# Two-layer hybrid of sliding-window attention with sinks and gated linear recurrence

A Trainium2 kernel in Tile, and a series of changes to it. Each change is traced through the code, then its result is given.

The kernel runs two layers over 512 tokens; each layer projects the normalised input slab by slab, runs 16 attention heads and 8 recurrence heads, and projects back with a residual add. Weight pieces arrive by DMA, are split into a high and a low F32R part by `w_conv`, and `mm3` adds three products per step into a `pj` bank. `merge` interleaves, in code order, the projection steps with `att_stream` or with a pair of `hgrn` generators, whose intermediate products use the rotating `sc` and `ac` banks. `hgrn` assembles a masked intra-chunk matrix in `A`, from 4-token groups up through levels 4 to 64, with `copy_predicated` and copies, and carries state between 128-token chunks. Semaphores come from the tracked accesses of each tile, slots are reused after the last access of the earlier tile, and `pin` keeps the small TensorE work in code order.

## The inputs

The reference program's inputs, by name, type and shape:

~~~text
x: float32 [1, 512, 1024]
w_in: float32 [2, 1024, 6400]
w_out: float32 [2, 2048, 1024]
g_pre: float32 [2, 1024]
g_post: float32 [2, 1024]
lb_param: float32 [2, 1024]
g_head: float32 [2, 128]
sinks: float32 [2, 16]
~~~

## The kernel

This version passes the check below.

~~~python
from collections import deque
from contextlib import ExitStack
import numpy as np
import concourse.bass as bass
import concourse.tile as tile
from concourse import mybir
from concourse._compat import with_exitstack
F32 = mybir.dt.float32
F32R = mybir.dt.float32r
U8 = mybir.dt.uint8
AF = mybir.ActivationFunctionType
ALU = mybir.AluOpType
AX = mybir.AxisListType
D_MODEL = 1024
SEQ = 512
DEPTH = 2
NT = SEQ // 128
KT = D_MODEL // 128
HEADS = 8
ATT_HEADS = 16
SCALE = 1.0 / np.sqrt(64.0)
EPS = 1e-6
NEG = -1e30
FLOOR = 1e-20
NSLAB = 12
QA, IV, FQ, ZA, ZH = 0, 2, 4, 8, 10
W_BUFS = 9
RAW_BUFS = 3
HG_N = 28
VLAG = 4
DEFER = 18
PJ, SC = 3, 3
LEAD = 4
POOL_SLABS = (QA,)
FB = 8
QB = 4
TB = {"s": 3, "a": 2, "b": 2, "u": 1, "z0": 2, "z1": 1}
def merge(*streams):
    live = [[g, 0.0, float(total)] for g, total in streams]
    while live:
        s = min(live, key=lambda e: e[1] / e[2])
        try:
            s[1] += next(s[0]) or 1.0
        except StopIteration:
            live.remove(s)
def chain(*gens):
    for g in gens:
        yield from g
def pair(a, b):
    gens = [a, b]
    while gens:
        for g in list(gens):
            try:
                yield next(g)
            except StopIteration:
                gens.remove(g)
def drain(g):
    for _ in g:
        pass
@with_exitstack
def hybrid_kernel(ctx: ExitStack, tc: tile.TileContext, x, wkv, win, wout, g_pre, g_post, lbp, ghead, sinks,
                  ident_c, cos_f, sin_f, cos_t, sin_t, masks_c, out):
    nc = tc.nc
    P = 128
    const = ctx.enter_context(tc.tile_pool(name="const", bufs=1))
    wp = ctx.enter_context(tc.tile_pool(name="wp", bufs=W_BUFS))
    hp = ctx.enter_context(tc.tile_pool(name="hp", bufs=1))
    big = ctx.enter_context(tc.tile_pool(name="big", bufs=1))
    tp = ctx.enter_context(tc.tile_pool(name="tp", bufs=2))
    sm = ctx.enter_context(tc.tile_pool(name="sm", bufs=4))
    ps = ctx.enter_context(tc.tile_pool(name="ps", bufs=2, space=bass.MemoryType.PSUM))
    dr = ctx.enter_context(tc.tile_pool(name="dr", bufs=1, space=bass.MemoryType.DRAM))
    def pin(ins):
        return tc.keep_in_program_order(ins)
    def pj():
        return ps.tile([P, 512], F32, tag="pj", name="pj", bufs=PJ)
    def sc():
        return ps.tile([P, 512], F32, tag="sc", name="sc", bufs=SC)
    def ac():
        return ps.tile([P, 512], F32, tag="ac", name="ac", bufs=8 - PJ - SC)
    def tmp(tag, dt=F32, n=1):
        t = tp.tile([P, n, 512] if n > 1 else [P, 512], dt, tag=tag, name=tag, bufs=TB[tag])
        return t
    def const_tile(src, shape, dt, name):
        t = const.tile(shape, dt, name=name)
        nc.sync.dma_start(t, src)
        return t
    x_mid = dr.tile([SEQ, D_MODEL], F32, name="x_mid")
    pieces = []
    slab_first = {}
    def plan(key, srcs):
        slab_first[key] = (len(pieces), len(srcs))
        pieces.extend(srcs)
    def plan_in(l, s):
        plan(("in", l, s), [win[l, s, k * P:(k + 1) * P, :] for k in range(KT)])
    def plan_out(l, part):
        base = {"h0": 0, "h1": 4, "a0": 8, "a1": 12}[part]
        plan(("out", l, part), [wout[l, ch, (base + k) * P:(base + k + 1) * P, :] for ch in range(2) for k in range(4)])
    ORDER = ["kv", QA, QA + 1, IV, IV + 1, FQ, ZA, FQ + 1, "a0", FQ + 2, ZA + 1, FQ + 3, "a1", ZH, "h0", ZH + 1, "h1"]
    plan_order = [(l, s) for l in range(DEPTH) for s in ORDER]
    for l in range(1, DEPTH):
        i = plan_order.index((l, "kv"))
        plan_order.insert(i - 1, plan_order.pop(i))
    for l, s in plan_order:
        if s == "kv":
            plan(("kv", l), [wkv[l, 2 * k * P:2 * (k + 1) * P, :].rearrange("(a p) c -> p a c", a=2) for k in range(KT // 2)])
        elif isinstance(s, int):
            plan_in(l, s)
        else:
            plan_out(l, s)
    on_pool = set()
    for key, (first, n) in slab_first.items():
        if key[0] == "kv" or key[2] in POOL_SLABS:
            on_pool.update(range(first, first + n))
    kv_pieces = {slab_first["kv", l][0] + j: l for l in range(DEPTH) for j in range(KT // 2)}
    kv_room = {0}
    ahead = {("kv", l): sum(slab_first["out", l - 1, "h1"]) for l in range(1, DEPTH)}
    for l in range(DEPTH - 1):
        ahead["out", l, "h1"] = sum(slab_first["out", l, "h1"]) - KT - LEAD
    raws = {}
    conv = {}
    state = {"raw": 0, "conv": 0}
    def w_load(n):
        while state["raw"] < min(n, len(pieces)):
            i = state["raw"]
            src = pieces[i]
            t = wp.tile([P, 512], F32, tag="raw", name="raw", bufs=RAW_BUFS)
            nc.sync.dma_start(t.rearrange("p (a c) -> p a c", a=2) if len(src.shape) == 3 else t, src)
            raws[i] = t
            state["raw"] += 1
    def w_conv(n):
        w_load(n)
        while state["conv"] < min(n, len(pieces)):
            i = state["conv"]
            if i in kv_pieces and kv_pieces[i] not in kv_room:
                return
            w_load(i + RAW_BUFS)
            v = raws.pop(i)
            if i in kv_pieces:
                hi, lo = (big.tile([P, 512], F32R, tag="v", name="wkv", bufs=8) for _ in range(2))
            else:
                hi = wp.tile([P, 512], F32R, tag="whi", name="whi")
                lo = wp.tile([P, 512], F32R, tag="wlo", name="wlo")
            nc.scalar.copy(hi, v)
            (nc.gpsimd if i in on_pool and i % 2 else nc.vector).tensor_tensor(lo, v, hi.bitcast(F32), op=ALU.subtract)
            conv[i] = (hi, lo)
            state["conv"] += 1
    def mm3(o, sta, mov, start, stop):
        nc.tensor.matmul(o, lhsT=sta[1], rhs=mov[0], start=start, stop=False)
        nc.tensor.matmul(o, lhsT=sta[0], rhs=mov[1], start=False, stop=False)
        nc.tensor.matmul(o, lhsT=sta[0], rhs=mov[0], start=False, stop=stop)
    waiting = []
    emitted = set()
    def later(steps, key, fn):
        waiting.append([steps, key, fn])
    def run_first():
        _, key, fn = waiting.pop(0)
        fn()
        emitted.add(key)
    def ensure(key):
        while key not in emitted:
            run_first()
    class Unit:
        def __init__(self, key, ks, sta, mov, evac, needs, ncol):
            self.key, self.ks, self.sta, self.mov, self.evac, self.needs, self.ncol = key, list(ks), sta, mov, evac, needs, ncol
            self.i = 0
    units, active, turn, slab_steps, slab_done = deque(), [], [0], {}, {}
    def enqueue(key, specs, ncol=512):
        for ks, sta, mov, evac, needs in specs:
            units.append(Unit(key, ks, sta, mov, evac, needs, ncol))
            slab_steps[key] = slab_steps.get(key, 0) + len(units[-1].ks)
            slab_done.setdefault(key, 0)
    def step():
        if not active or (len(active) == 1 and units and 2 * (len(active[0].ks) - active[0].i) <= len(active[0].ks)):
            u = units.popleft()
            first, n = slab_first[u.key]
            w_conv(first + n)
            u.w = [conv[first + j] for j in range(n)]
            for key in u.needs:
                ensure(key)
            u.o = pj()[:, 0:u.ncol]
            active.append(u)
        u = active[turn[0] % len(active)]
        turn[0] += 1
        k = u.ks[u.i]
        mm3(u.o, u.sta(k, u.w), u.mov(k, u.w), u.i == 0, u.i == len(u.ks) - 1)
        u.i += 1
        for e in waiting:
            e[0] -= 1
        while waiting and waiting[0][0] <= 0:
            run_first()
        slab_done[u.key] += 1
        first, n = slab_first[u.key]
        w_conv(ahead.get(u.key, first + n) + slab_done[u.key] * KT // slab_steps[u.key] + LEAD)
        if u.i == len(u.ks):
            active.remove(u)
            u.evac(u.o)
    def remaining(key):
        return sum(len(u.ks) - u.i for u in list(active) + list(units) if slab_first[u.key][0] <= slab_first[key][0])
    def through(key):
        while slab_done[key] < slab_steps[key]:
            step()
            yield 1.0
    def until(cond):
        while not cond():
            step()
    def proj_tok(key, ops, ncol, evac, need):
        if ncol == 512:
            mov = lambda k, w: w[k]
        else:
            mov = lambda k, w: tuple(t[:, (k % 2) * ncol:(k % 2 + 1) * ncol] for t in w[k // 2])
        enqueue(key, [(range(KT), lambda k, w, tt=tt: ops(k, tt), mov, lambda o, tt=tt: evac(tt, o), [need + (tt,)])
                      for tt in range(NT)], ncol)
    def proj_feat(key, l, evac):
        enqueue(key, [(range(KT), lambda k, w, m=m: (w[k][0][:, m * P:(m + 1) * P], w[k][1][:, m * P:(m + 1) * P]),
                       lambda k, w: (hT[l][0][:, k, :], hT[l][1][:, k, :]), lambda o, m=m: evac(m, o),
                       [("h", l, tt) for tt in range(NT)]) for m in range(4)])
    hT = {}
    def split_psum(hi, lo, src):
        nc.scalar.copy(hi, src)
        nc.vector.tensor_tensor(lo, src, hi.bitcast(F32), op=ALU.subtract)
    def rstd_of(ss, n, width, tagname):
        t = sm.tile([P, n], F32, tag=tagname, name=tagname)
        nc.gpsimd.tensor_scalar(t, ss, 1.0 / width, EPS, op0=ALU.mult, op1=ALU.add)
        r = sm.tile([P, n], F32, tag=tagname + "r", name=tagname + "r")
        nc.gpsimd.tensor_tensor(r, t, mhalf[:, 0:n], op=ALU.pow)
        return r
    def rstd2(ss):
        t = sm.tile([P, 1], F32, tag="s1", name="s1")
        nc.vector.scalar_tensor_tensor(t, ss[:, 0:1], EPS, ss[:, 1:2], op0=ALU.add, op1=ALU.add)
        r = sm.tile([P, 1], F32, tag="r1", name="r1")
        nc.gpsimd.tensor_tensor(r, t, mhalf[:, 0:1], op=ALU.pow)
        return r
    def halves(tag):
        t = tmp(tag, n=2)
        return [t[:, 0], t[:, 1]]
    def load_g(g):
        t = halves("b")
        for c in range(2):
            nc.sync.dma_start(t[c], g[c * 512:(c + 1) * 512].partition_broadcast(P))
        return t
    def pre_norm(tt, xt, g, hT, key, defer=0):
        ss = sm.tile([P, 2], F32, tag="ss", name="ss")
        xn2 = big.tile([P, 2, 512], F32, tag="q", name="xn", bufs=QB)
        for c in range(2):
            junk = tmp("u")
            nc.scalar.activation(junk, xt[c], AF.Square, scale=1.0 / 32.0, accum_out=ss[:, c:c + 1])
        r = rstd2(ss)
        for c in range(2):
            xn = xn2[:, c]
            nc.vector.scalar_tensor_tensor(xn, xt[c], r, g[c], op0=ALU.mult, op1=ALU.mult)
            def rest(c=c, xn=xn):
                o = sc()
                for j in range(4):
                    pin(nc.tensor.transpose(o[:, j * P:(j + 1) * P], xn[:, j * P:(j + 1) * P], ident))
                ov = o.rearrange("p (k t) -> p k t", k=4)
                sl = (slice(None), slice(4 * c, 4 * c + 4), slice(tt * P, (tt + 1) * P))
                split_psum(hT[0][sl], hT[1][sl], ov)
            later(defer, key if c == 1 else None, rest)
            if not defer:
                run_first()
    def new_hT():
        return (hp.tile([P, KT, SEQ], F32R, tag="hhi", name="hhi"), hp.tile([P, KT, SEQ], F32R, tag="hlo", name="hlo"))
    def layer(l, last):
        hops = lambda k, tt: tuple(t[:, k, tt * P:(tt + 1) * P] for t in hT[l])
        kst, vst, rot, oa = [], [], [], []
        def kv_evac(tt, o):
            if tt == 0:
                for _ in range(2):
                    kst.append([big.tile([P, 512], F32R, tag="fk", name="kst", bufs=FB) for _ in range(2)])
                    vst.append(big.tile([P, NT, P], F32R, tag="fk", name="vst", bufs=FB))
                rot.append(big.tile([P, 2, 512], F32, tag="q", name="cs", bufs=QB))
                nc.sync.dma_start(rot[0][:, 0], cos_f)
                nc.sync.dma_start(rot[0][:, 1], sin_f)
            rk = tmp("s")
            raw = rk[:, 0:256]
            nc.scalar.copy(raw, o)
            k4 = raw[:, 0:128].rearrange("p (v d) -> p v d", v=2)
            x1, x2 = k4[:, :, 0:32], k4[:, :, 32:64]
            cb = kcos[:, tt, :].unsqueeze(1).broadcast_to([P, 2, 32])
            sb = ksin[:, tt, :].unsqueeze(1).broadcast_to([P, 2, 32])
            kk = rk[:, 256:512].rearrange("p (v d) -> p v d", v=2)
            m = sm.tile([P, 4, 2, 32], F32, tag="km", name="km", bufs=1)
            nc.vector.tensor_tensor(m[:, 0], x1, cb, op=ALU.mult)
            nc.vector.tensor_tensor(m[:, 1], x2, sb, op=ALU.mult)
            nc.vector.tensor_tensor(m[:, 2], x2, cb, op=ALU.mult)
            nc.vector.tensor_tensor(m[:, 3], x1, sb, op=ALU.mult)
            nc.vector.tensor_tensor(kk[:, :, 0:32], m[:, 0], m[:, 1], op=ALU.subtract)
            nc.vector.tensor_tensor(kk[:, :, 32:64], m[:, 2], m[:, 3], op=ALU.add)
            nc.scalar.copy(kk[:, :, 64:128], kk[:, :, 0:64])
            def rest():
                kt = sc()
                ts_ = slice(tt * P, (tt + 1) * P)
                for v in range(2):
                    pin(nc.tensor.transpose(kt[:, v * P:(v + 1) * P], kk[:, v, :], ident))
                for v in range(2):
                    split_psum(kst[v][0][:, ts_], kst[v][1][:, ts_], kt[:, v * P:(v + 1) * P])
            later(16, ("k", l, tt), rest)
            for v in range(2):
                vr = raw[:, 128 + 64 * v:192 + 64 * v]
                nc.scalar.copy(vst[v][:, tt, 0:64], vr)
                nc.vector.tensor_tensor(vst[v][:, tt, 64:128], vr, vst[v][:, tt, 0:64].bitcast(F32), op=ALU.subtract)
        qs = {}
        def qa_stream(s):
            hold = {}
            def evac(m, o):
                cosf, sinf = rot[0][:, 0], rot[0][:, 1]
                if m % 2 == 0:
                    hold["a"] = a = big.tile([P, 2, 512], F32, tag="oy", name="rot", bufs=6)
                    nc.vector.tensor_tensor(a[:, 0], o, cosf, op=ALU.mult)
                    nc.vector.tensor_tensor(a[:, 1], o, sinf, op=ALU.mult)
                    return
                g = 2 * s + m // 2
                a = hold["a"]
                b = big.tile([P, 2, 512], F32, tag="oy", name="rot", bufs=6)
                nc.vector.tensor_tensor(b[:, 0], o, sinf, op=ALU.mult)
                nc.vector.tensor_tensor(b[:, 1], o, cosf, op=ALU.mult)
                stack = dr.tile([2, 2, P, 512], F32, tag="stack", name="stack", bufs=4)
                nc.gpsimd.tensor_tensor(a[:, 0], a[:, 0], b[:, 0], op=ALU.subtract)
                nc.gpsimd.tensor_tensor(b[:, 1], b[:, 1], a[:, 1], op=ALU.add)
                for r, h in ((a[:, 0], b[:, 0]), (b[:, 1], a[:, 1])):
                    nc.scalar.copy(h.bitcast(F32R), r)
                    nc.vector.tensor_tensor(r.bitcast(F32R), r, h, op=ALU.subtract)
                for j, t in ((0, a), (1, b)):
                    nc.sync.dma_start(stack[j].rearrange("i p t -> p i t"), t)
                st = big.tile([P, 4, 512], F32R, tag="b8", name="qs", bufs=2)
                for row, j, i in ((0, 1, 0), (32, 0, 1), (64, 0, 0), (96, 1, 1)):
                    nc.sync.dma_start(st[row:row + 32].bitcast(F32), stack[j, i].rearrange("(h p) t -> p h t", h=4))
                qs[g] = st
            proj_feat(("in", l, QA + s), l, evac)
        am4 = amask.unsqueeze(1).broadcast_to([P, 4, P])
        am2 = amask.unsqueeze(1).broadcast_to([P, 2, P])
        def att_scores(g, n):
            v = g // 2
            q = qs[g]
            hs = slice(4 * g, 4 * g + 4)
            t_ = slice(n * P, (n + 1) * P)
            mx_ = sm.tile([P, 4], F32, tag="mx", name="mx")
            cur = []
            if n == 0:
                S = sc()
                for h in range(4):
                    for p in range(2):
                        pin(nc.tensor.matmul(S[:, h * P:(h + 1) * P], lhsT=q[:, h, t_], rhs=kst[v][p][:, 0:P],
                                         start=(h == 0 and p == 0), stop=(h == 3 and p == 1)))
                Sv = S.rearrange("p (h s) -> p h s", h=4)
                nc.vector.copy_predicated(Sv, am4, neg.unsqueeze(2).broadcast_to([P, 4, P]))
                nc.vector.tensor_reduce(mx_, Sv, axis=AX.X, op=ALU.max)
                cur = [Sv[:, h, :] for h in range(4)]
            else:
                for hp_ in range(2):
                    S = sc()
                    for h in range(2):
                        for p in range(2):
                            pin(nc.tensor.matmul(S[:, h * 256:(h + 1) * 256], lhsT=q[:, 2 * hp_ + h, t_],
                                             rhs=kst[v][p][:, (n - 1) * P:(n + 1) * P],
                                             start=(h == 0 and p == 0), stop=(h == 1 and p == 1)))
                    Sv = S.rearrange("p (h s) -> p h s", h=2)
                    nc.vector.copy_predicated(Sv[:, :, P:2 * P], am2, Sv[:, :, 0:P])
                    nc.vector.tensor_reduce(mx_[:, 2 * hp_:2 * hp_ + 2], Sv[:, :, P:2 * P], axis=AX.X, op=ALU.max)
                    cur += [Sv[:, h, P:2 * P] for h in range(2)]
            negm = sm.tile([P, 4], F32, tag="negm", name="negm")
            nc.vector.scalar_tensor_tensor(negm, mx_, -SCALE, nsnk[:, l, hs], op0=ALU.mult, op1=ALU.min)
            ds_ = sm.tile([P, 4], F32, tag="ds", name="ds")
            nc.vector.tensor_tensor(ds_, snk[:, l, hs], negm, op=ALU.add)
            pt = tmp("s")
            sums = sm.tile([P, 4], F32, tag="sums", name="sums")
            for h in range(4):
                nc.scalar.activation(pt[:, h * P:(h + 1) * P], cur[h], AF.Exp, bias=negm[:, h:h + 1], scale=SCALE,
                                     accum_out=sums[:, h:h + 1])
            es = sm.tile([P, 4], F32, tag="es", name="es")
            nc.scalar.activation(es, ds_, AF.Exp)
            nc.vector.tensor_tensor(sums, sums, es, op=ALU.add)
            nc.vector.reciprocal(sums, sums)
            pv = pt.rearrange("p (h s) -> p h s", h=4)
            nc.gpsimd.tensor_tensor(pv, pv, sums.unsqueeze(2).broadcast_to([P, 4, P]), op=ALU.mult)
            return pt
        def att_transpose(g, n, pt, odd):
            T = sc()
            for h in range(4):
                pin(nc.tensor.transpose(T[:, h * P:(h + 1) * P], pt[:, h * P:(h + 1) * P], ident))
            tt_ = tmp("a", F32R, 2)
            split_psum(tt_[:, 0], tt_[:, 1], T)
            if n == 0:
                return [(n, tt_[:, 0]), (n, tt_[:, 1])]
            terms = []
            for which in range(2):
                if which == 0:
                    d = big.tile([P, 2, 512], F32R, tag="oy", name="pcur", bufs=6) if odd else tmp("b", F32R, 2)
                else:
                    d = big.tile([P, 2, 512], F32R, tag="q", name="pprev", bufs=QB)
                sg = -1 if which == 0 else 1
                nc.gpsimd.affine_select(out=d.rearrange("p a (h t) -> p (a h) t", h=4),
                                        in_=tt_.bitcast(F32).rearrange("p a (h t) -> p (a h) t", h=4),
                                        pattern=[[0, 8], [-sg, P]], compare_op=ALU.is_ge, fill=0.0,
                                        base=-which, channel_multiplier=sg)
                terms += [(n - which, d[:, 0]), (n - which, d[:, 1])]
            return terms
        def att_value(g, n, terms):
            v = g // 2
            t_ = slice(n * P, (n + 1) * P)
            if g == len(oa):
                oa.append(big.tile([P, 2, 512], F32, tag="oy", name="oa", bufs=6))
            U = ac()
            for i, (blk, d) in enumerate(terms):
                pin(nc.tensor.matmul(U, lhsT=vst[v][:, blk, :], rhs=d, start=(i == 0), stop=(i == len(terms) - 1)))
            ul = tmp("u")
            nc.scalar.copy(ul[0:64, :], U[64:128, :])
            Uv = U.rearrange("p (a b t) -> p a b t", a=2, b=2)
            lv = ul.rearrange("p (a b t) -> p a b t", a=2, b=2)
            for b in range(2):
                nc.vector.tensor_tensor(oa[g][64 * b:64 * b + 64, :, t_], Uv[0:64, :, b, :], lv[0:64, :, b, :], op=ALU.add)
        def att_stream(steps):
            pts, terms = {}, {}
            n = len(steps)
            for tt in range(NT):
                ensure(("k", l, tt))
            for i in range(n + VLAG):
                if i < n:
                    until(lambda: steps[i][0] in qs)
                    pts[i] = att_scores(*steps[i])
                    yield 1.0
                if 2 <= i <= n + 1:
                    terms[i - 2] = att_transpose(*steps[i - 2], pts.pop(i - 2), i % 2)
                    yield 1.0
                if i >= VLAG:
                    att_value(*steps[i - VLAG], terms.pop(i - VLAG))
                    yield 1.0
        vt = {}
        def iv_stream(s):
            def evac(tt, o):
                t = big.tile([P, 512], F32, tag="v", name="vt", bufs=8)
                nc.scalar.copy(t, o)
                vt[s, tt] = t
            proj_tok(("in", l, IV + s), hops, 512, evac, ("h", l))
        fT, kT, qT = {}, {}, {}
        def fq_stream(p):
            def evac(m, o):
                h = 2 * p + m % 2
                if m < 2:
                    f = big.tile([P, 512], F32, tag="fk", name="f", bufs=FB)
                    k = big.tile([P, 512], F32, tag="fk", name="k", bufs=FB)
                    nc.scalar.activation(f, o, AF.Sigmoid)
                    nc.scalar.activation(k, o, AF.Sigmoid, scale=-1.0)
                    nc.vector.tensor_scalar(f, f, lb_a[:, l, h:h + 1], lb_b[:, l, h:h + 1], op0=ALU.mult, op1=ALU.add)
                    nc.gpsimd.tensor_scalar(k, k, lb_a[:, l, h:h + 1], lb_c[:, l, h:h + 1], op0=ALU.mult, op1=ALU.add)
                    fT[h], kT[h] = f, k
                else:
                    if m == 2:
                        qT["t"] = big.tile([P, 2, 512], F32, tag="q", name="q", bufs=QB)
                    qT[h] = qT["t"][:, m - 2]
                    nc.scalar.activation(qT[h], o, AF.Silu)
            proj_feat(("in", l, FQ + p), l, evac)
        on = {}
        def hgrn(h):
            f, k, q = fT.pop(h), kT.pop(h), qT.pop(h)
            A = a_tiles[h % 2]
            f4 = f.rearrange("p (b j) -> p b j", j=4)
            k4 = k.rearrange("p (b j) -> p b j", j=4)
            q4 = q.rearrange("p (b j) -> p b j", j=4)
            e, re = halves("a")
            e4 = e.rearrange("p (b j) -> p b j", j=4)
            re4 = re.rearrange("p (b j) -> p b j", j=4)
            nc.vector.tensor_scalar(e4[:, :, 1], f4[:, :, 2], 1e-10, None, op0=ALU.max)
            nc.vector.tensor_scalar(e4[:, :, 2], f4[:, :, 2], 1e10, 1.0, op0=ALU.mult, op1=ALU.min)
            nc.vector.tensor_tensor(e4[:, :, 0], e4[:, :, 1], f4[:, :, 1], op=ALU.mult)
            nc.vector.tensor_tensor(e4[:, :, 3], e4[:, :, 2], f4[:, :, 3], op=ALU.mult)
            nc.vector.reciprocal(re, e)
            qb, kb = halves("b")
            qb4 = qb.rearrange("p (b j) -> p b j", j=4)
            kb4 = kb.rearrange("p (b j) -> p b j", j=4)
            nc.vector.tensor_tensor(qb4[:, :, 0:2], q4[:, :, 0:2], re4[:, :, 0:2], op=ALU.mult)
            nc.vector.tensor_tensor(qb4[:, :, 2:4], q4[:, :, 2:4], e4[:, :, 2:4], op=ALU.mult)
            nc.vector.tensor_tensor(kb4[:, :, 0:2], k4[:, :, 0:2], e4[:, :, 0:2], op=ALU.mult)
            nc.vector.tensor_tensor(kb4[:, :, 2:4], k4[:, :, 2:4], re4[:, :, 2:4], op=ALU.mult)
            yield 5.0
            LB = sc()
            for n in range(NT):
                c = slice(n * P, (n + 1) * P)
                pin(nc.tensor.matmul(LB[:, c], lhsT=kb[:, c], rhs=qb[:, c], start=True, stop=True))
            nc.vector.copy_predicated(A.rearrange("p (n t) -> p n t", n=NT), bmask.unsqueeze(1).broadcast_to([P, NT, P]),
                                      LB.rearrange("p (n t) -> p n t", n=NT))
            yield 1.0
            w23 = sm.tile([P, P], F32, tag="w23", name="w23", bufs=2)
            s0 = sm.tile([P, P], F32, tag="s0", name="s0", bufs=2)
            nc.vector.tensor_tensor(w23, f4[:, :, 2], f4[:, :, 3], op=ALU.mult)
            nc.vector.tensor_tensor(s0, f4[:, :, 1], w23, op=ALU.mult)
            nc.gpsimd.tensor_tensor(k4[:, :, 2], k4[:, :, 2], f4[:, :, 3], op=ALU.mult)
            nc.gpsimd.tensor_tensor(k4[:, :, 1], k4[:, :, 1], w23, op=ALU.mult)
            nc.gpsimd.tensor_tensor(k4[:, :, 0], k4[:, :, 0], s0, op=ALU.mult)
            nc.vector.tensor_tensor(f4[:, :, 1], f4[:, :, 0], f4[:, :, 1], op=ALU.mult)
            nc.vector.tensor_tensor(f4[:, :, 2], f4[:, :, 1], f4[:, :, 2], op=ALU.mult)
            nc.vector.tensor_tensor(f4[:, :, 3], f4[:, :, 1], w23, op=ALU.mult)
            nc.vector.tensor_tensor(q, q, f, op=ALU.mult)
            qp, ks = q, k
            tot = f4[:, :, 3]
            yield 1.5
            for hh in (4, 8, 16, 32, 64):
                nb = SEQ // (2 * hh)
                qv = qp.rearrange("p (b two j) -> p b two j", two=2, j=hh)
                kv_ = ks.rearrange("p (b two j) -> p b two j", two=2, j=hh)
                if hh <= 16:
                    L = sc()
                    per = nb // NT
                    for n in range(NT):
                        pin(nc.tensor.matmul(L[:, n * 64:(n + 1) * 64], lhsT=ks[:, n * P:(n + 1) * P],
                                         rhs=qv[:, n * per:(n + 1) * per, 1, :], start=True, stop=True))
                    Av = A.rearrange("p (n b two j) -> p n b two j", n=NT, two=2, j=hh)[:, :, :, 1, :]
                    mv = lmask[hh].rearrange("p (b j) -> p b j", j=hh).unsqueeze(1).broadcast_to([P, NT, per, hh])
                    nc.vector.copy_predicated(Av, mv, L[:, 0:256].rearrange("p (n b j) -> p n b j", n=NT, j=hh))
                elif hh == 32:
                    L = sc()
                    for n in range(NT):
                        for b in range(2):
                            o_ = n * P + 64 * b
                            pin(nc.tensor.matmul(L[64 * b:64 * b + 32, n * 32:(n + 1) * 32], lhsT=ks[:, o_:o_ + 32],
                                             rhs=qp[:, o_ + 32:o_ + 64], start=True, stop=True))
                    Av = A.rearrange("p (n t) -> p n t", n=NT)
                    for b in range(2):
                        nc.scalar.copy(Av[64 * b:64 * b + 32, :, 64 * b + 32:64 * b + 64],
                                       L[64 * b:64 * b + 32, 0:128].rearrange("p (n t) -> p n t", n=NT))
                else:
                    L = sc()
                    for n in range(NT):
                        o_ = n * P
                        pin(nc.tensor.matmul(L[0:64, n * 64:(n + 1) * 64], lhsT=ks[:, o_:o_ + 64],
                                         rhs=qp[:, o_ + 64:o_ + 128], start=True, stop=True))
                    nc.scalar.copy(A.rearrange("p (n t) -> p n t", n=NT)[0:64, :, 64:128],
                                   L[0:64, 0:256].rearrange("p (n t) -> p n t", n=NT))
                tv = tot.rearrange("p (b two) -> p b two", two=2)
                nc.vector.tensor_tensor(qv[:, :, 1, :], qv[:, :, 1, :], tv[:, :, 0].unsqueeze(2).broadcast_to([P, nb, hh]), op=ALU.mult)
                nc.gpsimd.tensor_tensor(kv_[:, :, 0, :], kv_[:, :, 0, :], tv[:, :, 1].unsqueeze(2).broadcast_to([P, nb, hh]), op=ALU.mult)
                t2 = sm.tile([P, nb], F32, tag=f"tot{hh}", name=f"tot{hh}", bufs=2)
                nc.vector.tensor_tensor(t2, tv[:, :, 0], tv[:, :, 1], op=ALU.mult)
                tot = t2
                yield 1.0
            KP = sc()
            for n in range(NT - 1):
                pin(nc.tensor.transpose(KP[:, n * P:(n + 1) * P], ks[:, n * P:(n + 1) * P], ident))
            kst_ = tmp("u")
            nc.scalar.copy(kst_[:, 0:384], KP[:, 0:384])
            yield 1.0
            vs = [vt[h // 4, n][:, (h % 4) * P:(h % 4 + 1) * P] for n in range(NT)]
            SU = ac()
            for n in range(NT - 1):
                pin(nc.tensor.matmul(SU[:, n * P:(n + 1) * P], lhsT=kst_[:, n * P:(n + 1) * P], rhs=vs[n], start=True, stop=True))
            st = sm.tile([P, 3, P], F32, tag="st", name="st", bufs=2)
            nc.scalar.copy(st[:, 0], SU[:, 0:P])
            for n in range(1, NT - 1):
                nc.vector.scalar_tensor_tensor(st[:, n], st[:, n - 1], tot[:, n:n + 1], SU[:, n * P:(n + 1) * P],
                                               op0=ALU.mult, op1=ALU.add)
            yield 1.0
            O = ac()
            for n in range(NT):
                c = slice(n * P, (n + 1) * P)
                pin(nc.tensor.matmul(O[:, c], lhsT=A[:, c], rhs=vs[n], start=(n == 0), stop=False))
            for n in range(1, NT):
                c = slice(n * P, (n + 1) * P)
                pin(nc.tensor.matmul(O[:, c], lhsT=qp[:, c], rhs=st[:, n - 1], start=False, stop=(n == NT - 1)))
            Ov = O.rearrange("p (n t) -> p n t", n=NT)
            sq = tmp("s")
            nc.scalar.activation(sq, O, AF.Square)
            ss = sm.tile([P, 4], F32, tag="hss", name="hss")
            nc.vector.tensor_reduce(ss, sq.rearrange("p (n t) -> p n t", n=NT), axis=AX.X, op=ALU.add)
            r = rstd_of(ss, 4, P, "hr")
            nc.vector.tensor_tensor(q.rearrange("p (n t) -> p n t", n=NT), Ov, r.unsqueeze(2).broadcast_to([P, NT, P]), op=ALU.mult)
            on[h] = q
            yield 2.0
        ops_t = {}
        def new_ops(b, s):
            ops_t[b, s] = tuple(big.tile([P, 4, 512], F32R, tag="b8", name="ops", bufs=2) for _ in range(2))
        def za_stream(s):
            def evac(m, o):
                if m == 0:
                    new_ops("a", s)
                hi, lo = ops_t["a", s]
                z, g = tmp("z0"), tmp("z1")
                nc.scalar.activation(z, o, AF.Silu)
                nc.vector.tensor_tensor(g, z, oa[2 * s + m // 2][:, m % 2, :], op=ALU.mult)
                nc.scalar.copy(hi[:, m, :], g)
                nc.vector.tensor_tensor(lo[:, m, :], g, hi[:, m, :].bitcast(F32), op=ALU.subtract)
                emitted.update(("o", l, "a", s, tt) for tt in range(NT) if m == 3)
            proj_feat(("in", l, ZA + s), l, evac)
        def zh_stream(s):
            def evac(tt, o):
                if tt == 0:
                    new_ops("h", s)
                hi, lo = ops_t["h", s]
                z, g = tmp("z0"), tmp("z1")
                nc.scalar.activation(z, o, AF.Silu)
                t_ = slice(tt * P, (tt + 1) * P)
                for j in range(4):
                    nc.vector.tensor_tensor(g[:, j * P:(j + 1) * P], z[:, j * P:(j + 1) * P], on[4 * s + j][:, t_], op=ALU.mult)
                def rest():
                    T = sc()
                    for j in range(4):
                        pin(nc.tensor.transpose(T[:, j * P:(j + 1) * P], g[:, j * P:(j + 1) * P], ident))
                    Tv = T.rearrange("p (j t) -> p j t", j=4)
                    nc.scalar.activation(hi[:, :, t_], Tv, AF.Copy, scale=gh[:, l:l + 1])
                    nc.vector.scalar_tensor_tensor(lo[:, :, t_], Tv, gh[:, l:l + 1], hi[:, :, t_].bitcast(F32), op0=ALU.mult, op1=ALU.subtract)
                later(5, ("o", l, "h", s, tt), rest)
            proj_tok(("in", l, ZH + s), hops, 512, evac, ("h", l))
        yt = {}
        def wo_stream(b, s, final=None):
            def evac(o, tt, ch):
                if (b, s) == ("a", 0):
                    if ch == 0:
                        yt[tt] = big.tile([P, 2, 512], F32, tag="oy", name="y", bufs=6)
                    nc.scalar.copy(yt[tt][:, ch], o)
                else:
                    with tc.high_priority(200 if final else 0):
                        nc.vector.tensor_tensor(yt[tt][:, ch], o, yt[tt][:, ch], op=ALU.add)
                if final is not None:
                    final(tt, ch)
            enqueue(("out", l, f"{b}{s}"),
                    [(range(4 * ch, 4 * ch + 4), lambda k, w, tt=tt: tuple(t[:, k % 4, tt * P:(tt + 1) * P] for t in ops_t[b, s]),
                      lambda k, w: w[k], lambda o, tt=tt, ch=ch: evac(o, tt, ch), [("o", l, b, s, tt)])
                     for tt, ch in ([(tt, ch) for tt in range(NT) for ch in range(2)] if final else
                                    [(tt, ch) for ch in range(2) for tt in range(NT)])])
        hT2 = {}
        def final(tt, ch):
            if ch == 0:
                if tt == 0:
                    hT2["gpost"] = load_g(g_post[l])
                    if not last:
                        hT2["gpre"] = load_g(g_pre[l + 1])
                        hT[l + 1] = new_hT()
                hT2["x"] = halves("a")
                for c in range(2):
                    nc.sync.dma_start(hT2["x"][c], (x if l == 0 else x_mid)[tt * P:(tt + 1) * P, c * 512:(c + 1) * 512])
                hT2["ss"] = sm.tile([P, 2], F32, tag="ss", name="ss")
            xt, ss, y = hT2["x"], hT2["ss"], yt[tt]
            junk = tmp("u")
            nc.scalar.activation(junk, y[:, ch], AF.Square, scale=1.0 / 32.0, accum_out=ss[:, ch:ch + 1])
            if ch == 0:
                nc.gpsimd.tensor_tensor(y[:, 0], y[:, 0], hT2["gpost"][0], op=ALU.mult)
                return
            yg = tmp("s")
            nc.vector.tensor_tensor(yg, y[:, 1], hT2["gpost"][1], op=ALU.mult)
            r = rstd2(ss)
            for c, v in ((0, y[:, 0]), (1, yg)):
                nc.vector.scalar_tensor_tensor(xt[c], v, r, xt[c], op0=ALU.mult, op1=ALU.add)
                nc.sync.dma_start((out if last else x_mid)[tt * P:(tt + 1) * P, c * 512:(c + 1) * 512], xt[c])
            if not last:
                pre_norm(tt, xt, hT2["gpre"], hT[l + 1], ("h", l + 1, tt), DEFER)
        for s_ in ORDER:
            if s_ == "kv":
                proj_tok(("kv", l), hops, 256, kv_evac, ("h", l))
            elif isinstance(s_, str):
                wo_stream(s_[0], int(s_[1]), final if s_ == "h1" else None)
            else:
                for base, n, f in ((QA, 2, qa_stream), (IV, 2, iv_stream), (FQ, 4, fq_stream), (ZA, 2, za_stream), (ZH, 2, zh_stream)):
                    if base <= s_ < base + n:
                        f(s_ - base)
        def run():
            hg = lambda a: (pair(hgrn(a), hgrn(a + 1)), HG_N)
            rest = lambda key: (through(key), remaining(key))
            until(lambda: 3 in qs)
            for _ in range(2):
                step()
            merge((att_stream([(g, n) for g in range(4) for n in range(NT)]), 50), rest(("in", l, FQ)))
            merge(hg(0), rest(("in", l, FQ + 1)))
            merge(hg(2), rest(("in", l, FQ + 2)))
            merge(hg(4), rest(("out", l, "a1")))
            merge(hg(6), rest(("out", l, "h0")))
            kv_room.add(l + 1)
            drain(through(("out", l, "h1")))
        return run
    def x_tile(tt):
        t = halves("a") if tt < 2 else (lambda v: [v[:, 0], v[:, 1]])(big.tile([P, 2, 512], F32, tag="oy", name="x0", bufs=6))
        for c in range(2):
            nc.sync.dma_start(t[c], x[tt * P:(tt + 1) * P, c * 512:(c + 1) * 512])
        return t
    xts = [x_tile(0)]
    ident = const_tile(ident_c, [P, P], F32, "ident")
    mhalf = const.tile([P, 4], F32, name="mhalf")
    nc.vector.memset(mhalf, -0.5)
    gpre = load_g(g_pre[0])
    w_load(1)
    for tt in range(1, NT):
        xts.append(x_tile(tt))
        w_load(1 + tt)
    zero = tmp("z1")
    nc.vector.memset(zero, 0.0)
    warm = ac()
    for _ in range(6):
        nc.tensor.matmul(warm, lhsT=zero[:, 0:P], rhs=zero, start=True, stop=True)
    hT[0] = new_hT()
    for tt in range(NT):
        pre_norm(tt, xts[tt], gpre, hT[0], ("h", 0, tt))
    mraw = tmp("u")
    nc.sync.dma_start(mraw[:, 0:448], masks_c)
    masks = const.tile([P, 448], U8, name="masks")
    nc.vector.tensor_copy(masks, mraw[:, 0:448])
    amask, bmask = masks[:, 0:128], masks[:, 128:256]
    lmask = {4: masks[:, 256:320], 8: masks[:, 320:384], 16: masks[:, 384:448]}
    kcos = const_tile(cos_t, [P, NT, 32], F32, "kcos")
    ksin = const_tile(sin_t, [P, NT, 32], F32, "ksin")
    neg = const.tile([P, 1], F32, name="neg")
    nc.vector.memset(neg, NEG)
    gh = const_tile(ghead.rearrange("l d -> d l"), [P, DEPTH], F32, "gh")
    snk = const.tile([P, DEPTH, ATT_HEADS], F32, name="snk")
    nc.sync.dma_start(snk, sinks.rearrange("l h -> (l h)").partition_broadcast(P))
    nsnk = const.tile([P, DEPTH, ATT_HEADS], F32, name="nsnk")
    nc.vector.tensor_scalar(nsnk, snk, -1.0, None, op0=ALU.mult)
    a_tiles = [const.tile([P, 512], F32, name=f"a_st{i}") for i in range(2)]
    for t in a_tiles:
        nc.gpsimd.memset(t, 0.0)
    lp = const_tile(lbp.rearrange("p l h -> p (l h)"), [P, DEPTH * HEADS], F32, "lp")
    lpv = lp.rearrange("p (l h) -> p l h", l=DEPTH)
    mx = const.tile([P, HEADS], F32, name="lb_mx")
    nc.vector.tensor_tensor(mx, lpv[:, 0], lpv[:, 1], op=ALU.max)
    le = const.tile([P, DEPTH, HEADS], F32, name="lb_e")
    for l in range(DEPTH):
        nc.vector.tensor_tensor(le[:, l], lpv[:, l], mx, op=ALU.subtract)
    nc.scalar.activation(le, le, AF.Exp)
    den0 = const.tile([P, HEADS], F32, name="lb_den")
    nc.vector.tensor_tensor(den0, le[:, 0], le[:, 1], op=ALU.add)
    nc.vector.reciprocal(den0, den0)
    for l in range(DEPTH):
        nc.vector.tensor_tensor(le[:, l], le[:, l], den0, op=ALU.mult)
    lb = const.tile([P, DEPTH, HEADS], F32, name="lb")
    nc.vector.tensor_tensor(lb[:, 0], le[:, 0], le[:, 0], op=ALU.subtract)
    nc.vector.tensor_tensor(lb[:, 1], le[:, 0], le[:, 1], op=ALU.add)
    nc.vector.tensor_tensor(lb[:, 1], lb[:, 1], le[:, 0], op=ALU.subtract)
    lb_a = const.tile([P, DEPTH, HEADS], F32, name="lb_a")
    nc.vector.tensor_scalar(lb_a, lb, -1.0, 1.0, op0=ALU.mult, op1=ALU.add)
    lb_b = const.tile([P, DEPTH, HEADS], F32, name="lb_b")
    nc.vector.tensor_scalar(lb_b, lb, FLOOR, None, op0=ALU.max)
    lb_c = const.tile([P, DEPTH, HEADS], F32, name="lb_c")
    nc.vector.tensor_tensor(lb_c, lb, lb_b, op=ALU.subtract)
    for run in [layer(l, l == DEPTH - 1) for l in range(DEPTH)]:
        run()
def _tables():
    half = 32
    inv = np.float32(10000.0) ** (-np.arange(half, dtype=np.float32) / np.float32(half))
    ang = np.arange(SEQ, dtype=np.float32)[:, None] * inv[None, :].astype(np.float32)
    c, s = np.cos(ang).astype(np.float32), np.sin(ang).astype(np.float32)
    cf = np.ascontiguousarray(np.tile(c.T, (4, 1)))
    sf = np.ascontiguousarray(np.tile(s.T, (4, 1)))
    ct = np.ascontiguousarray(c.reshape(NT, 128, half).transpose(1, 0, 2))
    st = np.ascontiguousarray(s.reshape(NT, 128, half).transpose(1, 0, 2))
    i = np.arange(128)
    am = (i[None, :] > i[:, None]).astype(np.float32)
    bm = ((i[:, None] // 4 == i[None, :] // 4) & (i[:, None] <= i[None, :])).astype(np.float32)
    lm = []
    for h in (4, 8, 16):
        t = i.reshape(-1, 2, h)[:, 1, :].reshape(-1)
        lm.append(((i[:, None] // (2 * h) == t[None, :] // (2 * h)) & (i[:, None] % (2 * h) < h)).astype(np.float32))
    return [np.eye(128, dtype=np.float32), cf, sf, ct, st, np.concatenate([am, bm] + lm, axis=1)]
def _layout(inp):
    x = np.ascontiguousarray(inp["x"].reshape(SEQ, D_MODEL))
    w = inp["w_in"]
    q_h, f_h, i_h, z_h = (w[:, :, j * 1024:(j + 1) * 1024] for j in range(4))
    q_a, k_a, v_a, z_a = w[:, :, 4096:5120], w[:, :, 5120:5248], w[:, :, 5248:5376], w[:, :, 5376:6400]
    wkv = np.ascontiguousarray(np.concatenate([k_a, v_a], axis=2))
    qa = q_a.reshape(DEPTH, D_MODEL, 4, 4, 2, 32).transpose(0, 1, 2, 4, 3, 5).reshape(DEPTH, D_MODEL, 1024)
    fq = np.stack([f_h.reshape(DEPTH, D_MODEL, 4, 256), q_h.reshape(DEPTH, D_MODEL, 4, 256)], axis=3).reshape(DEPTH, D_MODEL, 2048)
    win = np.concatenate([qa, i_h, fq, z_a, z_h], axis=2)
    win = np.ascontiguousarray(win.reshape(DEPTH, D_MODEL, NSLAB, 512).transpose(0, 2, 1, 3))
    wout = np.ascontiguousarray(inp["w_out"].reshape(DEPTH, 2048, 2, 512).transpose(0, 2, 1, 3))
    lbp = np.ascontiguousarray(inp["lb_param"].reshape(DEPTH, HEADS, 128).transpose(2, 0, 1))
    return [x, wkv, win, wout, inp["g_pre"], inp["g_post"], lbp, inp["g_head"], inp["sinks"]]
def kernel(**inputs):
    import concourse.bacc as _bacc
    from concourse.bass_utils import run_bass_kernel_spmd as _run
    inputs = {k: np.ascontiguousarray(v) for k, v in inputs.items()}
    nc = _bacc.Bacc("TRN2", target_bir_lowering=False, num_devices=1)
    names = ["x", "wkv", "win", "wout", "g_pre", "g_post", "lbp", "g_head", "sinks",
             "ident", "cos_f", "sin_f", "cos_t", "sin_t", "masks"]
    arrays, args = {}, []
    for name, a in zip(names, _layout(inputs) + _tables()):
        a = np.ascontiguousarray(a)
        arrays[f"in_{name}_dram"] = a
        args.append(nc.dram_tensor(f"in_{name}_dram", a.shape, mybir.dt.from_np(a.dtype), kind="ExternalInput").ap())
    args.append(nc.dram_tensor("out_0_dram", (SEQ, D_MODEL), F32, kind="ExternalOutput").ap())
    with tile.TileContext(nc) as tc:
        hybrid_kernel(tc, *args)
    r = _run(nc, [arrays], core_ids=[0])
    return r.results[0]["out_0_dram"].reshape(1, SEQ, D_MODEL)
~~~

## The check

Each version is built for the chip and then run in the instruction-level simulator with its race detector on. The run must end, and the outputs must be finite and agree with the reference within bounds. A version can fail by a data race (a PSUM bank conflict among them), a semaphore race, a deadlock, NaN or inf, wrong values, a read of memory that it has not written, or a refusal by the build. The simulator fills memory that was never written with NaN and refuses most reads of bytes that still belong to an earlier tile. Tile gives a tile its slot at its first write; tiles of one tag take their slots in the order in which the code first writes them, while other ready work may be reordered; a deadlock over slots is found when the kernel is built.

## Change 1, to the kernel above

~~~diff
--- before.py
+++ after.py
@@ -74,8 +74,13 @@
         return tc.keep_in_program_order(ins)
     def pj():
         return ps.tile([P, 512], F32, tag="pj", name="pj", bufs=PJ)
+    sc_tiles = [ps.tile([P, 512], F32, tag=f"sc{i}", name=f"sc{i}", bufs=1) for i in range(SC)]
+    sc_turn = [0]
+    for t in sc_tiles:
+        nc.vector.memset(t, 0.0)
     def sc():
-        return ps.tile([P, 512], F32, tag="sc", name="sc", bufs=SC)
+        sc_turn[0] += 1
+        return sc_tiles[sc_turn[0] % SC]
     def ac():
         return ps.tile([P, 512], F32, tag="ac", name="ac", bufs=8 - PJ - SC)
     def tmp(tag, dt=F32, n=1):
@@ -476,8 +481,9 @@
             yield 5.0
             LB = sc()
             for n in range(NT):
-                c = slice(n * P, (n + 1) * P)
-                pin(nc.tensor.matmul(LB[:, c], lhsT=kb[:, c], rhs=qb[:, c], start=True, stop=True))
+                for b in range(2):
+                    c = slice(n * P + 64 * b, n * P + 64 * b + 64)
+                    pin(nc.tensor.matmul(LB[64 * b:64 * b + 64, c], lhsT=kb[:, c], rhs=qb[:, c], start=True, stop=True))
             nc.vector.copy_predicated(A.rearrange("p (n t) -> p n t", n=NT), bmask.unsqueeze(1).broadcast_to([P, NT, P]),
                                       LB.rearrange("p (n t) -> p n t", n=NT))
             yield 1.0
@@ -501,10 +507,12 @@
                 kv_ = ks.rearrange("p (b two j) -> p b two j", two=2, j=hh)
                 if hh <= 16:
                     L = sc()
-                    per = nb // NT
+                    per, half = nb // NT, nb // NT // 2
                     for n in range(NT):
-                        pin(nc.tensor.matmul(L[:, n * 64:(n + 1) * 64], lhsT=ks[:, n * P:(n + 1) * P],
-                                         rhs=qv[:, n * per:(n + 1) * per, 1, :], start=True, stop=True))
+                        for b in range(2):
+                            o_, blk = n * P + 64 * b, n * per + b * half
+                            pin(nc.tensor.matmul(L[64 * b:64 * b + 64, n * 64 + 32 * b:n * 64 + 32 * b + 32], lhsT=ks[:, o_:o_ + 64],
+                                             rhs=qv[:, blk:blk + half, 1, :], start=True, stop=True))
                     Av = A.rearrange("p (n b two j) -> p n b two j", n=NT, two=2, j=hh)[:, :, :, 1, :]
                     mv = lmask[hh].rearrange("p (b j) -> p b j", j=hh).unsqueeze(1).broadcast_to([P, NT, per, hh])
                     nc.vector.copy_predicated(Av, mv, L[:, 0:256].rearrange("p (n b j) -> p n b j", n=NT, j=hh))
@@ -522,11 +530,12 @@
                 else:
                     L = sc()
                     for n in range(NT):
-                        o_ = n * P
-                        pin(nc.tensor.matmul(L[0:64, n * 64:(n + 1) * 64], lhsT=ks[:, o_:o_ + 64],
+                        o_, b, m = n * P, n % 2, n // 2
+                        pin(nc.tensor.matmul(L[64 * b:64 * b + 64, m * 64:(m + 1) * 64], lhsT=ks[:, o_:o_ + 64],
                                          rhs=qp[:, o_ + 64:o_ + 128], start=True, stop=True))
-                    nc.scalar.copy(A.rearrange("p (n t) -> p n t", n=NT)[0:64, :, 64:128],
-                                   L[0:64, 0:256].rearrange("p (n t) -> p n t", n=NT))
+                    Av = A.rearrange("p (m b t) -> p m b t", m=NT // 2, b=2)
+                    for b in range(2):
+                        nc.scalar.copy(Av[0:64, :, b, 64:128], L[64 * b:64 * b + 64, 0:128].rearrange("p (m t) -> p m t", m=NT // 2))
                 tv = tot.rearrange("p (b two) -> p b two", two=2)
                 nc.vector.tensor_tensor(qv[:, :, 1, :], qv[:, :, 1, :], tv[:, :, 0].unsqueeze(2).broadcast_to([P, nb, hh]), op=ALU.mult)
                 nc.gpsimd.tensor_tensor(kv_[:, :, 0, :], kv_[:, :, 0, :], tv[:, :, 1].unsqueeze(2).broadcast_to([P, nb, hh]), op=ALU.mult)
~~~

The change replaces the rotating `sc` pool with three persistent zeroed tiles, computes only the 64-wide diagonal blocks for `LB` and `hh <= 16`, and spreads the `hh == 64` products over both partition halves. Two things are to be checked: whether all that `copy_predicated` reads of `LB` and `L` is written and correct where the masks select, and whether the `hh == 64` copies return each block to its `n`.

`nc.vector.memset(t, 0.0)` writes all 128 by 512 elements of each of three tiles, and each has its own tag with `bufs=1`, so its bytes never pass to another tile. Every user reads its tile in the code before the third later `sc()` call, so the tracked accesses order each reuse. What a matmul skips in `LB` or `L` is thus zero or an older result of the same tile. `bm` selects inside groups of 4 tokens, which lie inside the 64-wide blocks. For `hh` 4, 8 and 16, `half` is 8, 4 and 2, so each product has 32 columns from the 64 tokens at `o_`; `lm` selects inside groups of 8, 16 or 32, which divide 64. Skipped positions have mask 0, and `A` keeps its value there.

At `hh == 64`, n = 0, 1, 2, 3 gives (b, m) = (0,0), (1,0), (0,1), (1,1): four disjoint blocks. `Av` places (m, b) at column 256m + 128b, which is 128n, and the copy for b reads partitions 64b to 64b+63 with column group m. Each block lands in rows 0 to 63, columns 128n+64 to 128n+127, where its tokens belong.

Verdict: it passes the check.

Result: the version passed the check.

## Change 2, to the kernel above

~~~diff
--- before.py
+++ after.py
@@ -114,21 +114,31 @@
             on_pool.update(range(first, first + n))
     kv_pieces = {slab_first["kv", l][0] + j: l for l in range(DEPTH) for j in range(KT // 2)}
     kv_room = {0}
-    ahead = {("kv", l): sum(slab_first["out", l - 1, "h1"]) for l in range(1, DEPTH)}
+    ahead = {("kv", l): sum(slab_first["out", l - 1, "h1"] if l else slab_first["kv", 0]) - LEAD for l in range(DEPTH)}
+    ahead.update({("in", l, IV): sum(slab_first["in", l, IV]) - KT for l in range(DEPTH)})
     for l in range(DEPTH - 1):
         ahead["out", l, "h1"] = sum(slab_first["out", l, "h1"]) - KT - LEAD
     raws = {}
     conv = {}
     state = {"raw": 0, "conv": 0}
+    homes = {}
+    def first_home(i):
+        if i < 4:
+            if i % 2 == 0:
+                homes["x"] = big.tile([P, 2, 512], F32, tag="oy", name="rawkv", bufs=6)
+            return homes["x"][:, i % 2]
+        if i % 4 == 0:
+            homes["b8"] = big.tile([P, 4, 512], F32R, tag="b8", name="rawiv", bufs=2)
+        return homes["b8"][:, i % 4].bitcast(F32)
     def w_load(n):
         while state["raw"] < min(n, len(pieces)):
             i = state["raw"]
             src = pieces[i]
-            t = wp.tile([P, 512], F32, tag="raw", name="raw", bufs=RAW_BUFS)
+            t = first_home(i) if i < 4 + KT else wp.tile([P, 512], F32, tag="raw", name="raw", bufs=RAW_BUFS)
             nc.sync.dma_start(t.rearrange("p (a c) -> p a c", a=2) if len(src.shape) == 3 else t, src)
             raws[i] = t
             state["raw"] += 1
-    def w_conv(n):
+    def w_conv(n, head=None):
         w_load(n)
         while state["conv"] < min(n, len(pieces)):
             i = state["conv"]
~~~

The change loads the first twelve weight pieces into `oy` and `b8` tiles instead of `raw` slots, and lowers `ahead` for the `kv` and `IV` slabs. Two things are to be checked: whether the `rawkv` and `rawiv` tiles are released in time for the later tiles of `oy` and `b8`, and whether `w_conv` still fills every `conv` entry before `step` reads it.

Before the rotary tiles, `oy` is first written by `rawkv` for pieces 0 and 1, `x0` for tt = 2, `rawkv` for pieces 2 and 3, and `x0` for tt = 3: four of six slots. The `rawkv` readers are the copies and subtractions of `w_conv(4)` at the first kv unit, far ahead of the rotary tiles, so those slots come free without needing any later tile. Pieces 4 to 11 fill both `b8` slots. The next `b8` tile is `qs`, written in a QA `evac`; popping the first QA unit has already called `w_conv(12)`. Those eight conversions take eight of nine `whi` and `wlo` slots and wait only for their loads, so both `b8` slots are released.

For `("kv", 0)`, `ahead` is 0 + 4 - 4 = 0, so the lookahead runs from 4 to 12. For IV, `ahead` is the slab's first piece. Both only bound early conversion: `step` calls `w_conv(first + n)` before it builds `u.w`. The only early return is for layer 1's kv pieces, and `kv_room.add(l + 1)` precedes the first unit of `h1`.

Verdict: it passes the check.

Result: the version passed the check.

## Change 3, to the kernel above

~~~diff
--- before.py
+++ after.py
@@ -74,8 +74,13 @@
         return tc.keep_in_program_order(ins)
     def pj():
         return ps.tile([P, 512], F32, tag="pj", name="pj", bufs=PJ)
+    sc_tiles = [ps.tile([P, 512], F32, tag=f"sc{i}", name=f"sc{i}", bufs=1) for i in range(SC)]
+    sc_turn = [0]
+    for t in sc_tiles:
+        nc.vector.memset(t, 0.0)
     def sc():
-        return ps.tile([P, 512], F32, tag="sc", name="sc", bufs=SC)
+        sc_turn[0] += 1
+        return sc_tiles[sc_turn[0] % SC]
     def ac():
         return ps.tile([P, 512], F32, tag="ac", name="ac", bufs=8 - PJ - SC)
     def tmp(tag, dt=F32, n=1):
@@ -476,8 +481,9 @@
             yield 5.0
             LB = sc()
             for n in range(NT):
-                c = slice(n * P, (n + 1) * P)
-                pin(nc.tensor.matmul(LB[:, c], lhsT=kb[:, c], rhs=qb[:, c], start=True, stop=True))
+                for b in range(2):
+                    c = slice(n * P + 64 * b, n * P + 64 * b + 64)
+                    pin(nc.tensor.matmul(LB[64 * b:64 * b + 64, c], lhsT=kb[:, c], rhs=qb[:, c], start=True, stop=True))
             nc.vector.copy_predicated(A.rearrange("p (n t) -> p n t", n=NT), bmask.unsqueeze(1).broadcast_to([P, NT, P]),
                                       LB.rearrange("p (n t) -> p n t", n=NT))
             yield 1.0
~~~

The change replaces the rotating `sc` pool with three persistent zeroed tiles taken in turn, and computes `LB` as two 64-by-64 diagonal blocks per 128 columns. Two things are to be checked: whether each tile that `sc()` hands out again is ordered after the last reads of its earlier contents, and whether every byte of `LB` that `copy_predicated` reads has been written and is correct where `bmask` selects.

`sc_turn` advances by one per call, so a tile comes back on the third later call. The longest holder is `att_scores` with n > 0: it takes two tiles and reads both through the `AF.Exp` activations before it returns, with no `yield` or `step` inside. `hgrn` reads `LB`, `L` and `KP` before its next `yield`, and `att_transpose` and each `rest` take one tile and empty it in the same call. All readers of the old contents therefore stand earlier in the code than the next writer, and the tracked write-after-read dependency on the same tile makes that writer wait.

`nc.vector.memset(t, 0.0)` writes all 512 columns of each tile before any hand-out, and with `bufs=1` per tag no other tile owns those bytes. The eight products write `LB[64 * b:64 * b + 64, c]`, rows and columns taken from the same 64 tokens; the rest is zero or an older result of this tile. `bm` requires equal `i // 4`, and 4 divides 64, so each selected pair lies in a computed block. The skipped values are read but never copied into `A`.

Verdict: it passes the check.

Result: the version passed the check.

## Change 4, on top of change 1

~~~diff
--- before.py
+++ after.py
@@ -507,12 +507,10 @@
                 kv_ = ks.rearrange("p (b two j) -> p b two j", two=2, j=hh)
                 if hh <= 16:
                     L = sc()
-                    per, half = nb // NT, nb // NT // 2
+                    per = nb // NT
                     for n in range(NT):
-                        for b in range(2):
-                            o_, blk = n * P + 64 * b, n * per + b * half
-                            pin(nc.tensor.matmul(L[64 * b:64 * b + 64, n * 64 + 32 * b:n * 64 + 32 * b + 32], lhsT=ks[:, o_:o_ + 64],
-                                             rhs=qv[:, blk:blk + half, 1, :], start=True, stop=True))
+                        pin(nc.tensor.matmul(L[:, n * 64:(n + 1) * 64], lhsT=ks[:, n * P:(n + 1) * P],
+                                         rhs=qv[:, n * per:(n + 1) * per, 1, :], start=True, stop=True))
                     Av = A.rearrange("p (n b two j) -> p n b two j", n=NT, two=2, j=hh)[:, :, :, 1, :]
                     mv = lmask[hh].rearrange("p (b j) -> p b j", j=hh).unsqueeze(1).broadcast_to([P, NT, per, hh])
                     nc.vector.copy_predicated(Av, mv, L[:, 0:256].rearrange("p (n b j) -> p n b j", n=NT, j=hh))
~~~

The change returns the `hh <= 16` levels to one full 128-partition matmul per `n`, keeping the persistent `sc_tiles` and the split `LB` and `hh == 64` products. Two things are to be checked: whether the columns of `L` line up with `lmask` and `Av` for each `hh`, and whether the parts of `LB` that its matmuls skip are initialised and excluded by `bmask`.

For `hh` 4, 8 and 16, `nb` is 64, 32 and 16, and `per` is 16, 8 and 4, so `per * hh` is 64 columns each time. Column b·hh + j of chunk n comes from `qv[:, n * per + b, 1, j]`, which is token 128n + 2·hh·b + hh + j. `_tables` builds `lm` from `i.reshape(-1, 2, h)[:, 1, :]`, whose entry b·h + j is token 2·h·b + h + j, and `Av` takes index 1 of `two` in the same layout. The three operands agree, and the four matmuls write all 128 partitions of `L[:, 0:256]`, all that the copy reads. `half` has no remaining use.

In the version it starts from, each `sc_tiles` entry is memset over all 512 columns and has a tag of its own with `bufs=1`. The blocks that the `LB` products skip, rows 0 to 63 against the upper 64 columns and the reverse, therefore hold zero or older results of the same tile. `bm` needs equal `i // 4`; no group of four crosses row 64, so every skipped position has mask 0 and `A` takes nothing from it.

Verdict: it passes the check.

Result: the version passed the check.

## Change 5, to the kernel above

~~~diff
--- before.py
+++ after.py
@@ -31,7 +31,7 @@
 DEFER = 18
 PJ, SC = 3, 3
 LEAD = 4
-POOL_SLABS = (QA,)
+POOL_SLABS = (IV, QA)
 FB = 8
 QB = 4
 TB = {"s": 3, "a": 2, "b": 2, "u": 1, "z0": 2, "z1": 1}
@@ -74,8 +74,11 @@
         return tc.keep_in_program_order(ins)
     def pj():
         return ps.tile([P, 512], F32, tag="pj", name="pj", bufs=PJ)
+    sc_tiles = [ps.tile([P, 512], F32, tag=f"sc{i}", name=f"sc{i}", bufs=1) for i in range(SC)]
+    sc_turn = [0]
     def sc():
-        return ps.tile([P, 512], F32, tag="sc", name="sc", bufs=SC)
+        sc_turn[0] += 1
+        return sc_tiles[sc_turn[0] % SC]
     def ac():
         return ps.tile([P, 512], F32, tag="ac", name="ac", bufs=8 - PJ - SC)
     def tmp(tag, dt=F32, n=1):
@@ -96,7 +99,7 @@
     def plan_out(l, part):
         base = {"h0": 0, "h1": 4, "a0": 8, "a1": 12}[part]
         plan(("out", l, part), [wout[l, ch, (base + k) * P:(base + k + 1) * P, :] for ch in range(2) for k in range(4)])
-    ORDER = ["kv", QA, QA + 1, IV, IV + 1, FQ, ZA, FQ + 1, "a0", FQ + 2, ZA + 1, FQ + 3, "a1", ZH, "h0", ZH + 1, "h1"]
+    ORDER = ["kv", IV, QA, QA + 1, IV + 1, FQ, ZA, FQ + 1, "a0", FQ + 2, ZA + 1, FQ + 3, "a1", ZH, "h0", ZH + 1, "h1"]
     plan_order = [(l, s) for l in range(DEPTH) for s in ORDER]
     for l in range(1, DEPTH):
         i = plan_order.index((l, "kv"))
~~~

The change makes the `sc` tiles three persistent buffers without a memset, moves the first `IV` slab ahead of the `QA` slabs, and lets GpSimd share its weight subtractions. Two things are to be checked: whether every region read from `sc_tiles` is written beforehand by the matmuls or transposes of that use, and whether the `vt` tiles get `v` slots after the `wkv` tiles under the new order.

`pre_norm`, `att_transpose` and the `zh` `rest` write four 128-column transposes, and `att_scores` writes 4 × 128 or 2 × 256 columns: all 512 each time. The kv `rest` reads the two blocks it transposed. `LB` gets four full 128-column products; `L` for `hh <= 16` gets 4 × 64 = 256 columns and is read to 256. At 32 and 64 the copies read exactly the partitions and columns of the matmuls, and `KP` writes and reads 384. No read touches a skipped byte. At most two tiles are held at once, in `att_scores`, so the third later call finds all earlier reads already in the code.

Tag `v` has 8 slots, and four kv pieces times hi and lo fill them. The first `vt` copy stands in the code after the eighth step of the first IV unit, when the last kv unit, half done at that unit's start, has issued its final matmul. Those matmuls need no `vt`, so all eight slots come free for four plus four `vt` tiles. Layer 1's `wkv` waits for `kv_room`, set after the last `hgrn`. The subtractions moved to GpSimd use only SBUF operands.

Verdict: it passes the check.

Result: the version passed the check.

## Change 6, to the kernel above

~~~diff
--- before.py
+++ after.py
@@ -476,8 +476,9 @@
             yield 5.0
             LB = sc()
             for n in range(NT):
-                c = slice(n * P, (n + 1) * P)
-                pin(nc.tensor.matmul(LB[:, c], lhsT=kb[:, c], rhs=qb[:, c], start=True, stop=True))
+                for b in range(2):
+                    c = slice(n * P + 64 * b, n * P + 64 * b + 64)
+                    pin(nc.tensor.matmul(LB[64 * b:64 * b + 64, c], lhsT=kb[:, c], rhs=qb[:, c], start=True, stop=True))
             nc.vector.copy_predicated(A.rearrange("p (n t) -> p n t", n=NT), bmask.unsqueeze(1).broadcast_to([P, NT, P]),
                                       LB.rearrange("p (n t) -> p n t", n=NT))
             yield 1.0
~~~

The change computes `LB` as two 64-by-64 diagonal blocks per 128 columns instead of one 128-by-128 product, with the tile still taken from the rotating `sc` pool. Two things are to be checked: whether the diagonal blocks cover every position that `bmask` selects, and whether every byte of `LB` that `copy_predicated` reads has been written in that tile.

`bm` is true where `i // 4` agrees for row and column and the row index is not larger. Groups of four never cross index 64, so every selected pair lies in rows and columns 64b to 64b+63 of one chunk. The new products fill exactly those blocks, with `kb[:, c]` and `qb[:, c]` from the same 64 tokens, so coverage holds.

Eight matmuls of 64 by 64 write 32,768 elements of a 128 by 512 tile, half of its 65,536. Rows 0 to 63 of the upper 64 columns in each chunk, and rows 64 to 127 of the lower 64, get no write. `copy_predicated` takes `LB.rearrange("p (n t) -> p n t", n=NT)`, the whole tile, and the mask limits what is stored, not what is read. `sc()` returns a new tile over one of three slots, and the eight `pre_norm` tiles of layer 0 have already gone through them before the first `hgrn`. The skipped bytes of its `LB` thus still belong to an earlier `sc` tile, and the simulator refuses this read. A chip would discard those values, since `bmask` is 0 there.

Verdict: it reads memory that it has not written, or goes out of bounds.

Result: the version read memory that it had not written, or went out of bounds.

~~~text
RuntimeError: Attempt to read data for psum tensor sc_2335 (id: 102) accessed memory that's potentially conflicting with
  - sc_1981 (line 78, id: 87)
~~~
